# A change to a kernel

A Trainium2 kernel in raw Bass. Each change is traced through the code before it is run; then its result is given, and at the end why.

## The inputs

From the reference program:

~~~python
D_MODEL = 1024
BATCH = 1
SEQ = 256
DEPTH = 2
N_HEADS = 16
HEAD_DIM = D_MODEL // N_HEADS
D_FF = 4 * D_MODEL
N_A_LAYERS = DEPTH // 2
N_B_LAYERS = DEPTH - N_A_LAYERS
MOBA_BLOCK = 256
MOBA_TOPK = 3
MOBA_Q_CHUNK = 16
FOX_Q_BLOCK = 128
RMS_EPS = 1e-6
NEG_INF = -1e30
DEPTH_2 = 1
EXPAND = 2
D_MIX = EXPAND * D_MODEL
D_SSD = D_MIX // 2
D_MLA = D_MIX - D_SSD
SSD_HEAD_DIM = 64
SSD_HEADS = D_SSD // SSD_HEAD_DIM
SSD_GROUPS = 2
SSD_HPG = SSD_HEADS // SSD_GROUPS
SSD_STATE = 128
CONV_WIDTH = 4
CHUNK = 128
MLA_HEADS = 8
QK_NOPE = 64
QK_ROPE = 32
QK_DIM = QK_NOPE + QK_ROPE
V_HEAD = D_MLA // MLA_HEADS
Q_LORA = 384
KV_LORA = 256
ROPE_THETA = 10000.0
Q_BLOCK = 128
D_FF_2 = 2816
N_MOD = 9
EPS = 1e-6
D_CONV = D_SSD + 2 * SSD_GROUPS * SSD_STATE
IN_WIDTHS = (D_SSD, D_SSD, SSD_GROUPS * SSD_STATE, SSD_GROUPS * SSD_STATE,
             SSD_HEADS, Q_LORA, KV_LORA, QK_ROPE)
D_IN_PROJ = sum(IN_WIDTHS)
IN_SPLITS = tuple(int(v) for v in np.cumsum(IN_WIDTHS)[:-1])
def setup_inputs(seed=0):
    out = dict(first_inputs(seed))
    for name, value in second_inputs(seed + 1).items():
        if name != "x":
            out[name + "_2"] = value
    return out
def setup_inputs(seed=0):
    import zlib
    import numpy as np
    out = dict(_drawn_inputs(seed))
    spreads = {}
    factors = {'attn_norm': 8.0,
     'kv_norm': 8.0,
     'mlp_norm': 3.275,
     'final_norm': 2.708,
     'conv_b_2': 7.442,
     'd_skip_2': 7.442,
     'ssd_norm_w_2': 3.302,
     'q_norm_w_2': 8.0,
     'kv_norm_w_2': 3.142,
     'mla_norm_w_2': 3.257,
     'norm_ffn2_2': 3.438}
    for name, (base, spread) in spreads.items():
        noise = np.random.default_rng([zlib.crc32(name.encode()), seed]).standard_normal(out[name].shape)
        drawn = base * np.exp(spread * noise) if base else spread * noise
        out[name] = __import__('jax').numpy.asarray(drawn.astype(out[name].dtype))
    for name, factor in factors.items():
        out[name] = (out[name] * factor).astype(out[name].dtype)
    return out
~~~

## The kernel

This version passes the check below. Parts that the changes do not touch are left out, as marked.

~~~python
import itertools
from contextlib import ExitStack
import numpy as np
import concourse.bass as bass
from concourse import mybir
ALU = mybir.AluOpType
ACT = mybir.ActivationFunctionType
AX_X = mybir.AxisListType.X
F32 = mybir.dt.float32
F32R = mybir.dt.float32r
I32 = mybir.dt.int32
U32 = mybir.dt.uint32
P = 128
S = 256
TT = S // P
D = 1024
CT = D // P
H = 16
DH = D // H
# ... lines 20 to 25 left out
VH = 128
# ... lines 27 to 29 left out
NEG = -1e30
EPS = 1e-6
SEG = S + P
Z0, XBC0, TAIL0 = 0, D, 2560
TAILW = 16 + QL + KVL + ROPE
DT0, CQ0, CKV0, KR0 = 0, 16, 16 + QL, 16 + QL + KVL
UNIT = 2048
AW = UNIT // CT
RING = 3
U_ATT0 = 0
U_V = 3
U_WO0 = U_ATT0 + 12
U_MLP0 = U_WO0 + 4
QK_POS = [0, 1, 2, 7, 8, 9, 10, 11]
QK_BANK = [0, 1, 2, 6, 7, 6, 7, 6]
WOVEN = 10
N_MLP = 2 * F1 // AW
U_ATT1 = U_MLP0 + N_MLP
U_WO1 = U_ATT1 + 12
U_MLP1 = U_WO1 + 4
U_FFN1 = U_MLP1 + N_MLP
N_FFN = 3 * F2 // AW
U_TAIL = U_FFN1 + N_FFN
U_X = [U_TAIL + k for k in (4, 5, 6, 9, 11, 13)]
U_UQ = U_TAIL + 7
U_KV = [U_TAIL + 10, U_TAIL + 12]
U_Z = U_TAIL + 14
U_OUT = U_Z + 4
U_FFN2 = U_OUT + 8
U_END = U_FFN2 + N_FFN
CH1 = F1 // AW
CH2 = F2 // AW
CHUNK0 = {"mlp0": 0, "mlp1": CH1, "ffn1": 2 * CH1, "ffn2": 2 * CH1 + CH2}
MLP_BODY = 3
FFN_BODY = 2
X_BANK = [4, 5, 6, 4, 5, 4]
STAGES = ["attn0", "o0", "mlp0", "kv", "q", "o1", "mlp1", "mix", "lat", "mla", "ssd"]
PAIRS = {s: 3 if s == "lat" else 4 for s in STAGES}
PAIR0 = {s: sum(PAIRS[r] for r in STAGES[:i]) for i, s in enumerate(STAGES)}
TR_STAGES = [s for s in STAGES if s not in ("q", "o0", "o1")]
TR0 = {s: sum(PAIRS[r] for r in TR_STAGES[:i]) for i, s in enumerate(TR_STAGES)}
TR0["q"] = TR0["kv"]
# ... lines 72 to 77 stand in the diff
HALF_GROUPS = [[(4, 8), (0, 4)], [(0, 1), (1, 2), (2, 4), (4, 8)]]
N_GROUPS = 6
N_GAINED = 5
ENTRY = {"ffn1": 0, "ffn2": 1}
PART = {"ffn1": 0, "mix": 1, "ffn2": 2, "out": 3}
ROWS_A = [("attn_norm", 16), ("mlp_norm", 16), ("kv_norm", 8), ("norm_ffn1_2", 8), ("norm_mix_2", 8),
          ("norm_ffn2_2", 8), ("ssd_norm_w_2", 8), ("mla_norm_w_2", 8), ("q_norm_w_2", 3), ("kv_norm_w_2", 2),
          ("c_2", 8), ("conv_b_2", 12)]
ROWS_B = [("b_ada_2", 72), ("conv_w_2", 48)]
COL_A = {n: sum(k for _, k in ROWS_A[:i]) for i, (n, _) in enumerate(ROWS_A)}
COL_B = {n: sum(k for _, k in ROWS_B[:i]) for i, (n, _) in enumerate(ROWS_B)}
NA = sum(k for _, k in ROWS_A)
NB = sum(k for _, k in ROWS_B)
ADA_TILES = 24
ADA_RING = 4
ADA0 = 5
ADA1 = 4
def build(nc, t_in, out):
    g = t_in
    with ExitStack() as ctx:
        def sb(name, shape, dt=F32):
            return ctx.enter_context(nc.sbuf_tensor(name, shape, dt))
        def sem(name):
            return ctx.enter_context(nc.semaphore(name))
        raw = sb("raw", [P, RING, UNIT])
        whi = sb("whi", [P, RING, UNIT], F32R)
        wlo = sb("wlo", [P, RING, UNIT], F32R)
        x = sb("x", [P, TT, D])
        xn = sb("xn", [P, TT, D])
        a2 = sb("a2", [P, CT, 2, S], F32R)
        bh = sb("bh", [P, CT, S], F32R)
        bl = sb("bl", [P, CT, S], F32R)
        hh = sb("hh", [P, MLP_BODY, 2, S], F32R)
        hl = sb("hl", [P, MLP_BODY, 2, S], F32R)
        work = sb("work", [P, 6 * SEG])
        stage = sb("stage", [P, 11264])
        gB = sb("gB", [P, D])
        nB = sb("nB", [P, D])
        ident = sb("ident", [P, P])
        identr = sb("identr", [P, P], F32R)
        maskv = sb("maskv", [P, S])
        maskt = sb("maskt", [P, P], F32R)
# ... lines 120 to 145 left out
        ps = ctx.enter_context(nc.psum_tensor("ps", [P, 8, 512], F32))
# ... lines 147 to 165 left out
        xs = st[:, 4096:6144].rearrange("p (t n) -> p t n", t=TT)
# ... lines 167 to 219 left out
        in_hi = sem("in_hi")
        in_ready = sem("in_ready")
# ... lines 222 to 281 left out
        sp_ln = sem("sp_ln")
        lf_done = sem("lf_done")
        crow_ps = sem("crow_ps")
        row_f = sem("row_f")
        crow_hi = sem("crow_hi")
        crow_done = sem("crow_done")
        wf_hi = sem("wf_hi")
        wf_done = sem("wf_done")
        sel_done = sem("sel_done")
        tok_copied2 = sem("tok_copied2")
        mq_tok2 = sem("mq_tok2")
        mqk_T = sem("mqk_T")
        mqk_copied = sem("mqk_copied")
        mqk_copied2 = sem("mqk_copied2")
        xs_tok2 = sem("xs_tok2")
        qtok_done = sem("qtok_done")
        lat_done = sem("lat_done")
        ssd_in = sem("ssd_in")
        mla_done = sem("mla_done")
        xdt_done = sem("xdt_done")
        tail_act = sem("tail_act")
        tail_dve = sem("tail_dve")
        lat_sq = sem("lat_sq")
        z_done = sem("z_done")
        z_raw = sem("z_raw")
        z_half = sem("z_half")
        krope_done = sem("krope_done")
        mla_act = sem("mla_act")
        ang_done = sem("ang_done")
        trig_done = sem("trig_done")
        al_exp = sem("al_exp")
        mq_tok = sem("mq_tok")
        conv0 = sem("conv0")
        conv_acc = sem("conv_acc")
        conv_out = sem("conv_out")
        xs_T = sem("xs_T")
        xs_tok = sem("xs_tok")
        cb_ps = sem("cb_ps")
        cb_done = sem("cb_done")
        ac_ps = sem("ac_ps")
        ac_done = sem("ac_done")
        row_ps = sem("row_ps")
# ... lines 324 to 329 stand in the diff
        out_ready = sem("out_ready")
        stored = sem("stored")
        def tiles(w):
            return w.rearrange("(c p) n -> p c n", p=P)
        qkv = tiles(g["moba_w_qkv"][0])
        foxq = tiles(g["fox_w_q"][0])
        wo = [tiles(g["w_o"][l]) for l in range(2)]
        wkv = tiles(g["w_kv"])
        up = [tiles(g["w_up"][l]) for l in range(2)]
        down = [tiles(g["w_down"][l]) for l in range(2)]
        ffn = [[tiles(g[f"ffn{k}_w_{m}_2"][0]) for m in ("gate", "up", "down")] for k in (1, 2)]
        win = tiles(g["w_in_2"][0])
        uq = tiles(g["w_uq_2"][0])
        ukv = tiles(g["w_ukv_2"][0])
        wout = tiles(g["w_out_2"][0])
        ada = tiles(g["w_ada_2"][0])
        bhf, blf = (a[:].rearrange("p c n -> p (c n)") for a in (bh, bl))
        def half_view(c0, c1):
            return tmp2[:, c0 // 4, (c0 % 4) * P:(c0 % 4 + c1 - c0) * P].rearrange("p (c n) -> p c n", c=c1 - c0)
        def slot(n):
            return n % RING
        def w_view(buf, s, kn, n):
            return buf[:, s, 0:kn * n].rearrange("p (c n) -> p c n", c=kn)
        def bank(b, n=512):
            return ps[:, b, 0:n]
        def by_c(a):
            return a.rearrange("p (c n) -> p c n", c=2)
        def both(b, half):
            return ps[:, b:b + 2, half * S:half * S + S]
        def banks(b, n):
            return ps[:].rearrange("p b n -> p (b n)")[:, 512 * b:512 * b + n]
        TOK_END = [U_ATT0 + U_V + 4, U_ATT1 + U_V + 4, U_TAIL + 4]
        FIRST_WO = [[(0, 0)], [(1, 0)], [(1, 1)], [(2, 0), (2, 1)], [(3, 0)], [(3, 1)]]
        HALF0 = [0, 2, 3, 5, 8, 11, 14]
        WO_BANK = [[6, 0], [7, 1]]
        O_BANK = [4, 5, 2, 3]
        RES_END = [U_MLP0, U_ATT1, U_MLP1, U_FFN1, U_TAIL, U_FFN2, U_END]
        def up_end(n0, i, j, per, body):
            first = n0 + (1 if per == 2 else 2)
            later = n0 + per * j + (0 if per == 2 else 1)
            return first if isinstance(i, int) and i == 0 and j == 0 else i * (per * body) + later
        def qk_half(m, odd):
# ... lines 372 to 396 left out
        def _(sp):
# ... lines 398 to 407 left out
            def d_units(n0, w, k0, count, cols):
                for u in range(count):
                    load(n0 + u, slot(n0 + u), w[:, k0 + 2 * u:k0 + 2 * u + 2, cols])
# ... lines 411 to 459 left out
            def attention(n0, wq, wk, k0, wv, v0):
                for m, u in enumerate(QK_POS):
                    if u == U_V + 4:
                        d_units(n0 + U_V, wv, 0, 4, slice(v0, v0 + D))
# ... lines 464 to 478 left out
            d_units(U_TAIL, win, 0, 4, slice(TAIL0, TAIL0 + TAILW))
# ... lines 480 to 495 left out
            d_units(U_OUT, wout, CT, 4, slice(0, D))
            d_units(U_OUT + 4, wout, 0, 4, slice(0, D))
            swiglu(U_FFN2, 1)
            sp.wait_ge(y_ready, 4)
# ... lines 500 to 505 left out
        def _(pool):
            G = nc.gpsimd
            n = [0]
            def link(ins):
                n[0] += 1
                ins.then_inc(pstep, 1)
                pool.wait_ge(pstep, n[0])
# ... lines 513 to 528 left out
            one = slice(DH, DH + 1)
# ... lines 530 to 560 left out
        def _(act):
# ... lines 562 to 588 left out
            def split_half(v, first_done):
                n = done[0]
                s, half = slot(n), UNIT // 2
                cols = slice(v * half, (v + 1) * half)
# ... lines 593 to 595 left out
                A.activation(whi[:, s, cols], raw[:, s, cols], ACT.Copy).then_inc(w_hi if v else first_done, 1)
# ... lines 597 to 604 left out
            def gained(stage_name, dst, gain, shift=None, npairs=4, bank_of=TBANK, ntiles=CT, first=0):
                for j in range(first, npairs):
                    act.wait_ge(tr_done, TR0[stage_name] + j + 1)
                    if stage_name == "q":
                        act.wait_ge(in_ready, PAIR0["kv"] + j + 1)
                    n = min(2, ntiles - 2 * j)
                    for q in range(n):
# ... lines 612 to 616 left out
                        else:
                            if j >= 2 and q == 0:
                                act.wait_ge(in_ready, PAIR0[stage_name] + j - 1)
# ... lines 620 to 628 left out
            def part_squares(b, t):
                for v in range(2):
                    cols = slice(512 * v, 512 * v + 512)
                    ins = part_square(b, t, v)
                    if b == 0:
                        act.wait_ge(xg_part, 2 * t + v + 1)
                        ins = A.activation(fscr[:, 4 + 2 * t + v], xn[:, t, cols], ACT.Square, scale=D ** -0.5,
# ... lines 636 to 648 left out
            def part_square(b, t, v):
                cols = slice(512 * v, 512 * v + 512)
                act.wait_ge(x_part, 4 * b + 2 * t + v + 1)
                return A.activation(fscr[:, 2 * t + v] if b == 0 else xn[:, t, cols], x[:, t, cols], ACT.Square,
                                    scale=D ** -0.5, accum_out=sums[:, 2 * t + v:2 * t + v + 1])
            def entry(stage_name, gain, shift):
                b, k = PART[stage_name], ENTRY[stage_name]
                def squares(v):
                    cols = slice(512 * v, 512 * v + 512)
                    ins = part_square(b, 1, v)
                    if b == 0:
                        act.wait_ge(xg_part, 3 + v)
                        ins = A.activation(fscr[:, 6 + v], xn[:, 1, cols], ACT.Square, scale=D ** -0.5,
# ... lines 662 to 699 left out
            def part_norm(b, ahead=None):
                root_table()
                for t in range(TT):
# ... lines 703 to 711 left out
                    cols = slice(512 * t, D)
                    A.activation(xn[:, t, cols], x[:, t, cols], ACT.Copy,
                                 scale=newt[:, 2, t:t + 1]).then_inc(xn_act, 1)
            def plain(h0, j, dst):
                act.wait_ge(pv_done, h0 + 4 * (j + 1))
                A.activation(dst, by_c(bank(4 + j % 2)), ACT.Copy).then_inc(in_hi, 1)
# ... lines 718 to 726 left out
            def p_copy(hg, h):
# ... lines 728 to 730 left out
                A.activation(pt[:, h % 2], bank(2 + h % 2, SEG), ACT.Copy).then_inc(p_copied, 1)
            def w_copy(hg, h):
# ... lines 733 to 735 left out
                A.activation(pt4[:, h % 4], bank(2 + h % 2, SEG), ACT.Copy).then_inc(p_copied, 1)
            def mla_heads(h0, scale):
                for h in range(HM):
                    head_exp(h0 + h, h, lambda b: bank(b, SEG), scale)
# ... lines 740 to 762 left out
            def block_heads(n0, h0, att):
                def p_exp(h):
                    head_exp(h0 + h, h, lambda b: bank(b, SEG), DH ** -0.5)
# ... lines 766 to 783 left out
            def chunk(cs, used_units, b, silu, buf, between=None):
# ... lines 785 to 789 left out
                if silu:
                    A.activation(hr, bank(b), ACT.Silu).then_inc(gated, 1)
# ... lines 792 to 795 left out
                else:
                    A.activation(hr, bank(b), ACT.Relu).then_inc(gated, 1)
# ... lines 798 to 880 left out
            col = lambda tab, cols, name, off=0: (lambda c: tab[:, cols[name] + off + c:cols[name] + off + c + 1])
# ... lines 882 to 923 left out
            gained("q", bh, col(vA, COL_A, "attn_norm", CT))
# ... lines 925 to 965 left out
            gained("lat", bh, lambda c: (vA[:, COL_A["q_norm_w_2"] + c:COL_A["q_norm_w_2"] + c + 1]),
# ... lines 967 to 983 left out
            kv_copy(1)
            splits(U_Z + 1)
            conv_silu(4)
            conv_tap0(5)
            splits(U_Z + 2)
            act.wait_ge(xs_T, 1)
            act.wait_ge(krope_done, 1)
            A.activation(xs[:, 0], banks(0, D), ACT.Copy).then_inc(xs_tok, 1)
            conv_silu(5)
            splits(U_Z + 3)
            act.wait_ge(w_used, U_Z + 2)
            A.activation(z[:, :, 0:512], ps[:, 6:8], ACT.Silu).then_inc(z_done, 1)
            act.wait_ge(mqk_T, 2)
            for b in range(4):
                ins = A.activation(qTm[0:QK, 2 * b:2 * b + 2], ps[0:QK, b].rearrange("p (h n) -> p h n", h=2), ACT.Copy)
            ins.then_inc(mqk_copied, 1)
            splits(U_OUT)
            mla_heads(2 * H, QK ** -0.5)
            for k, (lo, hi) in enumerate(O_PARTS):
                if k:
                    act.wait_ge(mla_sq, k)
                for t in range(TT):
                    act.wait_ge(o_ready, 2 * k + t + 1)
                    ins = A.activation(sq_scratch[:, t, 0:(hi - lo) * VH], xn[:, t, lo * VH:hi * VH], ACT.Square,
                                       accum_out=sums[:, 2 * k + t:2 * k + t + 1])
                ins.then_inc(mla_sq, 1)
            act.wait_ge(row_f, 2)
            A.activation(rowc[0:H], rowf[0:H], ACT.Copy).then_inc(crow_hi, 1)
            act.wait_ge(r_ready, 3)
            A.activation(xn[:, 1], xn[:, 1], ACT.Copy, scale=newt[:, 2, 1:2]).then_inc(mla_act, 1)
            def mla_gain(c):
                act.wait_ge(tr_done, TR0["mla"] + c // 2 + 1)
                w = COL_A["mla_norm_w_2"] + c
                ins = A.activation(bh[:, c], ps[:, MLA_BANK[c // 2], (c % 2) * S:(c % 2 + 1) * S], ACT.Copy,
                                   scale=vA[:, w:w + 1])
                if c % 2:
                    ins.then_inc(in_hi, 1)
            act.wait_ge(ac_done, 1)
            for h in range(H):
                act.wait_ge(row_ps, h + 1)
                if h >= 2:
                    act.wait_ge(dec_m, h - 1)
# ... lines 1026 to 1033 stand in the diff
            for t in range(TT):
                act.wait_ge(y_ready, t + 1)
                for gr in range(2):
                    ins = A.activation(xn[:, t, 512 * gr:512 * gr + 512], xs[:, t, 512 * gr:512 * gr + 512],
                                       ACT.Square, accum_out=sums[:, 2 * t + gr:2 * t + gr + 1])
                ins.then_inc(ssd_sq, 1)
            splits(U_OUT + 4)
            gained("ssd", ah, col(vA, COL_A, "ssd_norm_w_2"))
            splits(U_FFN2 - 1)
            act.wait_ge(w_used, U_OUT + 4)
            spare_split()
            entry("ffn2", *mod(2))
            gate_copy(2, 0.5)
            swiglu(U_FFN2, CHUNK0["ffn2"])
            root_table()
            for t in range(TT):
                part_squares(PART["out"], t)
                root(PART["out"], t)
                act.wait_ge(r_part, 2 * PART["out"] + t + 1)
                act.wait_ge(pre_out, t + 1)
                A.activation(x[:, t, 0:512], hs if t == 0 else hr, ACT.Copy, scale=newt[:, 2, t:t + 1]).then_inc(out_act, 1)
                act.wait_ge(out_act, t + 1)
                act.dma_start(out[0, t * P:(t + 1) * P, 0:512], x[:, t, 0:512]).then_inc(stored, 16)
        @block.vector
        def _(dve):
            V = nc.vector
            n = [0]
            done = [0]
            def link(ins):
                n[0] += 1
                ins.then_inc(dstep, 1)
                dve.wait_ge(dstep, n[0])
            def split(u, s, size=UNIT):
                if isinstance(u, int):
                    dve.wait_ge(w_hi, u + 1)
                else:
                    dve.wait_ge(w_hi, u[1] * 6 + (u[0] + 1))
                V.tensor_tensor(wlo[:, s, 0:size], raw[:, s, 0:size], whi[:, s, 0:size].bitcast(F32),
                                ALU.subtract).then_inc(w_lo, 1)
            def splits(upto):
                while done[0] <= upto:
                    split(done[0], slot(done[0]), unit_size(done[0]))
# ... lines 1076 to 1082 left out
            def up_split(k, v):
                u = done[0]
                s, half = slot(u), UNIT // 2
                cols = slice(v * half, (v + 1) * half)
# ... lines 1087 to 1090 left out
                V.tensor_tensor(wlo[:, s, cols], raw[:, s, cols], whi[:, s, cols].bitcast(F32),
# ... lines 1092 to 1094 left out
            def rstd(cols, width, ready=None):
                m = newt[:, 0, 0:cols]
                link(V.tensor_scalar(m, sums[:, 0:cols], 1.0 / width, EPS, ALU.mult, ALU.add))
                return rsqrt(cols, ready)
            def rsqrt(cols, ready=None):
                m, guess, y, p = (newt[:, k, 0:cols] for k in range(4))
# ... lines 1101 to 1125 left out
            def gained(stage_name, hi, lo, gain, shift=None, npairs=4, bank_of=TBANK, ntiles=CT, first=0):
                for j in range(first, npairs):
                    dve.wait_ge(in_hi, PAIR0[stage_name] + j + 1)
# ... lines 1129 to 1140 left out
                    ins.then_inc(in_ready, 1)
            def token_group(e, t, i):
                c0, c1 = HALF_GROUPS[t][i]
                tt = slice(t * P, t * P + P)
# ... lines 1145 to 1175 left out
            def half_split(t):
                tt = slice(t * P, t * P + P)
# ... lines 1178 to 1180 left out
            def plain(stage_name, j, hi, lo):
                dve.wait_ge(in_hi, PAIR0[stage_name] + j + 1)
                V.tensor_tensor(lo, by_c(bank(4 + j % 2)), hi.bitcast(F32), ALU.subtract).then_inc(in_ready, 1)
# ... lines 1184 to 1212 left out
            def block_heads(n0, h0, att, stage_name):
                scale = DH ** -0.5
                def p_max(h):
                    dve.wait_ge(scored, h0 + h + 1)
                    head_max(h0 + h, h, bank(h % 2, SEG), scale)
# ... lines 1218 to 1246 left out
            def mla_heads(h0, scale):
                for h in range(HM):
                    dve.wait_ge(scored, h0 + h + 1)
                    head_max(h0 + h, h, bank(h % 2, SEG), scale)
# ... lines 1251 to 1275 left out
            def residual(idx, t, v):
# ... lines 1277 to 1281 left out
                V.tensor_tensor(xv, xv, bank(WO_BANK[t][v]), ALU.add).then_inc(x_ready if v else x_half, 1)
# ... lines 1283 to 1288 left out
            def scaled_residual_halves(idx, k):
                for t in range(TT):
                    residual_wait(idx, t)
                    for v, done_ in ((0, x_half), (1, x_ready)):
                        xv = x[:, t, v * 512:v * 512 + 512]
                        V.scalar_tensor_tensor(xv, bank(2 * t + v), rsq[:, k, t:t + 1], xv,
# ... lines 1295 to 1318 left out
            def gained_part(idx, k, t, v):
                cols = slice(v * 512, v * 512 + 512)
                part_wait(idx, t, v)
                V.scalar_tensor_tensor(x[:, t, cols], bank(2 * t + v), rsq[:, k, t:t + 1], x[:, t, cols],
                                       ALU.mult, ALU.add).then_inc(x_part, 1)
                dve.wait_ge(x_part, 2 * t + v + 1)
                V.tensor_tensor(xn[:, t, cols], x[:, t, cols], nB[:, cols], ALU.mult).then_inc(xg_part, 1)
# ... lines 1326 to 1358 left out
            def gated_part(idx, b, t, halves=(0, 1)):
                for v in halves:
                    cols = slice(v * 512, v * 512 + 512)
                    part_wait(idx, t, v)
                    link(V.tensor_tensor(xn[:, t, cols], gB[:, cols], bank(2 * t + v), ALU.mult))
                    V.tensor_tensor(x[:, t, cols], x[:, t, cols], xn[:, t, cols], ALU.add).then_inc(x_part, 1)
# ... lines 1365 to 1372 left out
            def first_product(e, t, cs):
                cols = slice(t * S, (t + 1) * S)
# ... lines 1375 to 1378 left out
                V.tensor_tensor(hs[:, cols], hr[:, cols], ps[:, 4 + t, S:2 * S], ALU.mult).then_inc(h_sq if t else sq_half, 1)
            def first_low(e, t, cs):
                tt = slice(t * P, (t + 1) * P)
# ... lines 1382 to 1388 left out
            def chunk(cs, b, silu, buf, between=None):
# ... lines 1390 to 1392 left out
                if silu:
                    V.tensor_tensor(hs, hr, bank(b + 1), ALU.mult).then_inc(h_sq, 1)
# ... lines 1395 to 1563 left out
            V.tensor_copy(vA[:, 0:na], bank(1, na)).then_inc(vecs, 1)
# ... lines 1565 to 1602 left out
            gained("q", bh, bl, gcol("attn_norm", CT))
# ... lines 1604 to 1610 left out
            link(V.tensor_tensor(by_t(sm[:, 0]), by_t(bank(3, TT * H)), hb[:, 0:1].to_broadcast([P, TT, H]), ALU.add))
# ... lines 1612 to 1660 left out
            gained("lat", bh, bl, gcol("q_norm_w_2"), npairs=3, bank_of=[0, 1, 2], ntiles=5)
# ... lines 1662 to 1719 left out
            dve.wait_ge(xs_T, 1)
            dve.wait_ge(krope_done, 1)
            V.tensor_copy(xs[:, 1], banks(2, D)).then_inc(xs_tok2, 1)
            splits(U_Z + 2)
            splits(U_Z + 3)
            dve.wait_ge(mqk_T, 1)
            for b in range(4):
                ins = V.tensor_copy(kTm[b // 2][0:QK, 2 * (b % 2):2 * (b % 2) + 2],
                                    ps[0:QK, b].rearrange("p (h n) -> p h n", h=2))
            ins.then_inc(mqk_copied2, 1)
            dve.wait_ge(xs_tok, 1)
            dve.wait_ge(xs_tok2, 1)
            def by_head(a):
                return a.rearrange("p (h n) -> p h n", h=H)
            for t in range(TT):
                ins = V.tensor_tensor(by_head(xdt[:, t]), by_head(xs[:, t]),
                                      by_t(sm[:, 5])[:, t].unsqueeze(2).to_broadcast([P, H, DH]), ALU.mult)
            ins.then_inc(xdt_done, 1)
            dve.wait_ge(xdt_done, 1)
            for t in range(TT):
                ins = V.tensor_tensor(by_head(xs[:, t]), by_head(xs[:, t]),
                                hb[:, 3].unsqueeze(2).to_broadcast([P, H, DH]), ALU.mult)
            link(ins)
            splits(U_OUT)
            mla_heads(2 * H, QK ** -0.5)
            dve.wait_ge(ac_ps, 1)
            V.tensor_copy(rowf[0:H, 0:S], ps[0:H, 3, 0:S])
            V.tensor_copy(rowf[0:H, S:SEG], ps[0:H, 3, P:S]).then_inc(row_f, 1)
            V.tensor_scalar(sm[:, 7], bank(2, TT * H), -1.0, None, ALU.mult).then_inc(ac_done, 1)
            dve.wait_ge(mla_sq, 2)
            link(V.tensor_tensor(sums[:, 0:2], sums[:, 0:2], sums[:, 2:4], ALU.add))
            dve.wait_ge(mla_sq, 3)
            link(V.tensor_tensor(sums[:, 0:2], sums[:, 0:2], sums[:, 4:6], ALU.add))
            r = rstd(2, D, r_ready)
            V.tensor_scalar(xn[:, 0], xn[:, 0], r[:, 0:1], None, ALU.mult).then_inc(mla_done, 1)
            rows_lo(1)
            dve.wait_ge(cb_ps, 1)
            for gr in range(2):
                ins = V.tensor_copy(cb[:, gr], bank(gr, SEG))
            ins.then_inc(cb_done, 1)
            dve.wait_ge(w_used, U_Z + 4)
# ... lines 1761 to 1769 stand in the diff
                ins = V.scalar_tensor_tensor(bl[:, c], ps[:, MLA_BANK[c // 2], (c % 2) * S:(c % 2 + 1) * S],
                                             gcol("mla_norm_w_2")(c), bh[:, c].bitcast(F32), ALU.mult, ALU.subtract)
                if c % 2:
                    ins.then_inc(in_ready, 1)
            for h in range(H):
                dve.wait_ge(dec_exp, h + 1)
# ... lines 1776 to 1792 stand in the diff
                for gr in range(2):
                    half = xs[:, t, 512 * gr:512 * gr + 512]
                    ins = V.tensor_scalar(half, half, r[:, 2 * t + gr:2 * t + gr + 1], None, ALU.mult)
                ins.then_inc(y_ready, 1)
            splits(U_OUT + 4)
            gained("ssd", ah, al, gcol("ssd_norm_w_2"))
            splits(U_FFN2 - 1)
            spare_split()
            entry(PART["ffn2"], 1, lambda t, v: gated_part(5, PART["ffn2"], t, (v,)), *mod(2))
            swiglu(U_FFN2, CHUNK0["ffn2"])
            dve.wait_ge(gate_done, 3)
            dve.wait_ge(nb_landed, 32)
            def scaled_out(t):
                V.scalar_tensor_tensor(x[:, t, 512:D], x[:, t, 512:D], newt[:, 2, t:t + 1], nB[:, 512:D],
                                       ALU.mult, ALU.mult).then_inc(out_ready, 1)
            gated_part(6, PART["out"], 0)
            dve.wait_ge(x_part, 4 * PART["out"] + 1)
            V.tensor_tensor(hs, x[:, 0, 0:512], nB[:, 0:512], ALU.mult).then_inc(pre_out, 1)
            part_rstd(PART["out"], 0)
            gated_part(6, PART["out"], 1, halves=(0,))
            scaled_out(0)
            gated_part(6, PART["out"], 1, halves=(1,))
            dve.wait_ge(x_part, 4 * PART["out"] + 3)
            V.tensor_tensor(hr, x[:, 1, 0:512], nB[:, 0:512], ALU.mult).then_inc(pre_out, 1)
            part_rstd(PART["out"], 1)
            scaled_out(1)
        @block.tensor
        def _(pe):
            T = nc.tensor
            def unit_wait(n):
                if isinstance(n, int):
                    pe.wait_ge(w_lo, n + 1)
                else:
                    pe.wait_ge(w_lo, n[1] * 6 + (n[0] + 1))
            def a_unit(n, s, b, xh, xl, stage_name=None):
                wh, wl = w_view(whi, s, CT, AW), w_view(wlo, s, CT, AW)
                outs = [ps[:, b, m * S:(m + 1) * S] for m in range(AW // P)]
                step = CT // 2 if stage_name == "attn0" else CT
                for c0 in range(0, CT, step):
                    if stage_name == "attn0" and c0 == 0:
                        pe.wait_ge(first_hi, 1)
                    else:
                        pe.wait_ge(w_hi, n + 1)
                    for c in range(c0, c0 + step):
                        if stage_name and c % 2 == 0:
                            pe.wait_ge(in_ready, PAIR0[stage_name] + c // 2 + 1)
# ... lines 1839 to 1851 left out
            def entry_unit(n, s, b, xh, xl, stage_name, within=None):
                unit_wait(n)
                wh, wl = w_view(whi, s, CT, AW), w_view(wlo, s, CT, AW)
                for c in range(CT):
                    if c % 2 == 0:
                        pe.wait_ge(in_ready, PAIR0[stage_name] + c // 2 + 1)
# ... lines 1858 to 1866 left out
            def first_half_units(n, e, within):
                tt, gate_o, up_o = slice(0, P), ps[:, 4, 0:S], ps[:, 4, S:2 * S]
                wh, wl = w_view(whi, slot(n + 1), CT, AW), w_view(wlo, slot(n + 1), CT, AW)
                unit_wait(n)
                for i, (c0, c1) in enumerate(HALF_GROUPS[0]):
                    pe.wait_ge(half_ready, N_GROUPS * e + i + 1)
                    for c in range(c0, c1):
                        T.matmul(gate_o, ah[:, c, tt], bh[:, c], start=(i == 0 and c == c0), stop=False)
                        T.matmul(gate_o, ah[:, c, tt], bl[:, c], start=False, stop=False)
                        T.matmul(gate_o, al[:, c, tt], bh[:, c], start=False, stop=(i == 1 and c == c1 - 1))
# ... lines 1877 to 1889 left out
            def second_half_units(n, e):
                tt, gate_o, up_o = slice(P, 2 * P), ps[:, 5, 0:S], ps[:, 5, S:2 * S]
                wh, wl = w_view(whi, slot(n + 1), CT, AW), w_view(wlo, slot(n + 1), CT, AW)
                for i, (c0, c1) in enumerate(HALF_GROUPS[1]):
                    pe.wait_ge(half_ready, N_GROUPS * e + len(HALF_GROUPS[0]) + i + 1)
                    for c in range(c0, c1):
                        T.matmul(gate_o, ah[:, c, tt], bh[:, c], start=(c == 0), stop=False)
                        T.matmul(gate_o, ah[:, c, tt], bl[:, c], start=False, stop=False)
                        gate_ins = T.matmul(gate_o, al[:, c, tt], bh[:, c], start=False, stop=False)
# ... lines 1899 to 1916 left out
            def last_d_unit(n, s, xh, xl, c0):
                unit_wait(n)
                wh, wl = w_view(whi, s, 2, D), w_view(wlo, s, 2, D)
                for t in range(TT):
                    tt = slice(t * P, (t + 1) * P)
# ... lines 1922 to 1967 left out
            def d_unit(n, s, b0, kn, width, xh, xl, c0, first, last, stage_name=None, per_t=2, halves=None):
                if halves is None:
                    unit_wait(n)
                wh, wl = w_view(whi, s, kn, width), w_view(wlo, s, kn, width)
                for k in range(kn):
                    c = c0 + k
                    if halves is not None:
                        if k == 0:
                            pe.wait_ge(down_lo, halves)
                        else:
                            unit_wait(n)
                    if stage_name and c % 2 == 0:
                        pe.wait_ge(in_ready, PAIR0[stage_name] + c // 2 + 1)
                    for t in range(TT):
                        tt = slice(t * P, (t + 1) * P)
                        outs = [(ps[:, b0 + per_t * t + v // 512, 0:min(512, width - v)], v, min(v + 512, width))
                                for v in range(0, width, 512)]
                        for o, v, e in outs:
                            T.matmul(o, xh[:, c, tt], wh[:, k, v:e], start=(first and k == 0), stop=False)
                        for o, v, e in outs:
                            T.matmul(o, xh[:, c, tt], wl[:, k, v:e], start=False, stop=False)
                        for o, v, e in outs:
                            ins = T.matmul(o, xl[:, c, tt], wh[:, k, v:e], start=False, stop=(last and k == kn - 1))
                ins.then_inc(w_used, 1)
            def d_units(n0, count, b0, xh, xl, stage_name=None, width=D, start=True):
                for u in range(count):
                    d_unit(n0 + u, slot(n0 + u), b0, 2, width, xh, xl, 2 * u, start and u == 0, u == count - 1,
# ... lines 1995 to 2037 left out
            def mla_heads(h0):
# ... lines 2039 to 2045 left out
                def values(h):
                    pe.wait_ge(p_copied, h0 + h + 1)
                    half, hc = divmod(h, HM // 2)
                    if h == 0:
                        pe.wait_ge(z_done, 1)
                    elif hc == 0:
                        pe.wait_ge(z_raw, 1)
                    cols = slice(hc * VH, (hc + 1) * VH)
                    pth = pt[:, h % 2]
                    v = [vm[:, t, h * VH:(h + 1) * VH] for t in range(TT)]
                    o = [ps[:, 6 - 2 * half + t, cols] for t in range(TT)]
# ... lines 2057 to 2069 left out
            def wo_part(n, t, v, c, first, last):
                wh, wl = w_view(whi, slot(n), 4, 512), w_view(wlo, slot(n), 4, 512)
                tt = slice(t * P, (t + 1) * P)
                xh, xl = (hh[:, c // 2, c % 2, tt], hl[:, c // 2, c % 2, tt]) if c < 6 else (ah[:, c, tt], al[:, c, tt])
                o = bank(WO_BANK[t][v])
# ... lines 2075 to 2077 left out
            def block_heads(n0, h0, att, stage_name, qh, ql):
# ... lines 2079 to 2093 left out
                def values(h):
                    pe.wait_ge(p_copied, h0 + h + 2)
                    if h >= 8 and h % 4 == 0:
                        pe.wait_ge(in_ready, PAIR0[stage_name] + h // 4 - 1)
# ... lines 2098 to 2118 left out
                d_unit(n0 + U_V + 3, slot(n0 + U_V + 3), 4, 2, D, ah, al, 6, False, True)
                for h in range(H):
# ... lines 2121 to 2128 left out
                    else:
                        if h == WOVEN:
                            weights_T(h)
                            unit_wait(n0 + 12)
                            pe.wait_ge(in_ready, PAIR0[stage_name] + 1)
# ... lines 2134 to 2136 left out
                        for c, t in FIRST_WO[h - WOVEN]:
                            if c % 2 == 0 and t == 0:
                                pe.wait_ge(in_ready, PAIR0[stage_name] + c // 2 + 1)
# ... lines 2140 to 2150 left out
            def pair_score(h):
                o = bank(h % 2, SEG)
# ... lines 2153 to 2155 left out
            def mla_score(h):
                o = bank(h % 2, SEG)
# ... lines 2158 to 2192 left out
            def wo_units(n0, stage_name, j):
# ... lines 2194 to 2198 left out
                for t in range(TT):
                    for v in range(2):
# ... lines 2201 to 2204 left out
                        for c in range(4, 8):
                            if t == 0 and v == 0 and c % 2 == 0:
                                pe.wait_ge(in_ready, PAIR0[stage_name] + c // 2 + 1)
                            ins = wo_part(n0 + 2 + v, t, v, c, False, c == 7)
                        ins.then_inc(half_done if t == 0 else w_used, 1)
            def wide_unit(n, s, b):
                unit_wait(n)
                wh, wl = w_view(whi, s, CT, AW), w_view(wlo, s, CT, AW)
                for m in range(AW // P):
                    for c in range(CT):
                        T.matmul(bank(b + m), wh[:, c, m * P:(m + 1) * P], a2[:, c].rearrange("p k n -> p (k n)"),
                                 start=(c == 0), stop=False)
                    for c in range(CT):
                        ins = T.matmul(bank(b + m, S), wl[:, c, m * P:(m + 1) * P], ah[:, c], start=False,
                                       stop=(c == CT - 1))
                ins.then_inc(w_used, 1)
            def mlp(n0, c0, stage_name, b0, nb):
# ... lines 2222 to 2230 left out
                def body(i):
                    st_ = isinstance(i, int)
                    for j in range(MLP_BODY):
# ... lines 2234 to 2248 left out
                        d_unit(u + 1 if st_ else (u + 1, i), slot(u + 1), 0, 2, D, hh[:, j], hl[:, j], 0,
# ... lines 2250 to 2262 left out
            def swiglu(n0, c0, stage_name, gates):
# ... lines 2264 to 2273 left out
                def body(i):
                    st_ = isinstance(i, int)
                    for j in range(FFN_BODY):
# ... lines 2277 to 2295 left out
                        d_unit(u + 2 if st_ else (u + 2, i), slot(u + 2), 0, 2, D, hh[:, j], hl[:, j], 0,
# ... lines 2297 to 2324 left out
            for u in range(3):
                d_unit(U_ATT0 + U_V + u, slot(U_ATT0 + U_V + u), 4, 2, D, ah, al, 2 * u, u == 0, False)
# ... lines 2327 to 2332 left out
            for c in range(CT):
                if c % 2 == 0:
                    pe.wait_ge(in_ready, PAIR0["kv"] + c // 2 + 1)
# ... lines 2336 to 2342 left out
            a_unit(U_ATT1 + 1, slot(U_ATT1 + 1), QK_BANK[1], bh, bl, "q")
# ... lines 2344 to 2348 left out
            for u in range(3):
# ... lines 2350 to 2354 left out
                d_unit(U_ATT1 + U_V + u, slot(U_ATT1 + U_V + u), 4, 2, D, ah, al, 2 * u, u == 0, False)
            pe.wait_ge(krow_landed, 16)
            block_heads(U_ATT1, H, 1, "o1", bh, bl)
# ... lines 2358 to 2360 left out
            def tail_half(t):
                tt = slice(t * P, (t + 1) * P)
# ... lines 2363 to 2389 left out
            pe.wait_ge(in_ready, PAIR0["mix"] + 1)
            tail_half(1).then_inc(w_used, 1)
            for u in range(1, 4):
                d_unit(U_TAIL + u, slot(U_TAIL + u), 0, 2, TAILW, ah, al, 2 * u, False, u == 3, "mix")
# ... lines 2394 to 2397 left out
            def z_unit(u):
# ... lines 2399 to 2401 left out
                d_unit(U_Z + u, slot(U_Z + u), 6 - 2 * v, 4, 512, ah, al, 4 * k, k == 0, k == 1, per_t=1)
            def z_part(u, t, o, first, last):
                n, c0 = U_Z + u, 4 * (u % 2)
                wh, wl = w_view(whi, slot(n), 4, 512), w_view(wlo, slot(n), 4, 512)
                tt = slice(t * P, (t + 1) * P)
# ... lines 2407 to 2423 left out
            pe.wait_ge(in_ready, PAIR0["lat"] + 3)
            d_unit(U_UQ, slot(U_UQ), 0, 2, 768, bh, bl, 0, True, False)
            d_unit(U_UQ + 1, slot(U_UQ + 1), 0, 1, 768, bh, bl, 2, False, True)
# ... lines 2427 to 2429 left out
            d_unit(U_KV[0], slot(U_KV[0]), 0, 2, 768, bh, bl, 3, True, True)
# ... lines 2431 to 2433 left out
            d_unit(U_KV[1], slot(U_KV[1]), 0, 2, 768, bh, bl, 3, True, True)
# ... lines 2435 to 2454 left out
            z_part(2, 0, bank(4), True, False)
            z_part(2, 1, bank(5), True, True).then_inc(w_used, 1)
# ... lines 2457 to 2460 left out
            z_part(3, 0, bank(4), False, True).then_inc(z_half, 1)
            mla_heads(2 * H)
            pe.wait_ge(ssd_in, 1)
            a = sm[:, 6].rearrange("p (t h) -> p t h", t=TT)
            T.matmul(ps[:, 2, 0:H], cum[:, 0:P], a[:, 0], start=True, stop=True)
            T.matmul(ps[:, 2, H:2 * H], cum[:, P:S], a[:, 0], start=True, stop=False)
            T.matmul(ps[:, 2, H:2 * H], cum[:, 0:P], a[:, 1], start=False, stop=True)
            T.matmul(ps[0:H, 3, 0:S], a[:, 0], cum[:], start=True, stop=False)
            T.matmul(ps[0:H, 3, P:S], a[:, 1], cum[:, 0:P], start=False, stop=True).then_inc(ac_ps, 1)
            pe.wait_ge(conv_out, 6)
            for gr in range(2):
                b_g, c_g = bc[:, gr], bc[:, 2 + gr]
                T.matmul(ps[:, gr, 0:S], b_g[:, 0:P], c_g, start=True, stop=True)
                ins = T.matmul(ps[:, gr, S:SEG], b_g[:, P:S], c_g[:, P:S], start=True, stop=True)
            ins.then_inc(cb_ps, 1)
            pe.wait_ge(o_ready, 4)
            z_part(3, 1, bank(4), True, True).then_inc(w_used, 1)
            gate_rows(1, (5, 6))
            pe.wait_ge(crow_done, 1)
            pe.wait_ge(cb_done, 1)
            pe.wait_ge(sel_done, 1)
            def decay_rows(h):
                if h >= 2:
                    pe.wait_ge(dec_exp, h - 1)
                o = bank(h % 2, SEG)
                T.matmul(o, selr[:, h:h + 1].to_broadcast([P, P]), rowc[:], start=True, stop=False)
                T.matmul(outer_blocks(o), identr[:], maskt[:].unsqueeze(1).to_broadcast([P, 2, P]), start=False,
                         stop=True).then_inc(row_ps, 1)
            for h in range(2):
                decay_rows(h)
            pe.wait_ge(row_f, 2)
            pe.wait_ge(z_raw, 2)
            transposes(xn, [(mla_done, 1), (mla_act, 1)], MLA_BANK)
            pe.wait_ge(xdt_done, 1)
            for h in range(H):
                if h + 2 < H:
                    decay_rows(h + 2)
                pe.wait_ge(dec_m, h + 1)
                half, hc = divmod(h, 8)
                if h == 0:
                    pe.wait_ge(gate_done, 2)
                elif hc == 0:
                    pe.wait_ge(in_ready, PAIR0["mla"] + 2)
                cols = slice(hc * DH, (hc + 1) * DH)
                m_, v = pb[:, h % 2], [xdt[:, t, h * DH:(h + 1) * DH] for t in range(TT)]
# ... lines 2506 to 2516 stand in the diff
            swiglu(U_FFN2, CHUNK0["ffn2"], "ffn2", 3)
_INS = ["x", "attn_norm", "moba_w_qkv", "fox_w_q", "w_o", "kv_norm", "w_kv", "w_f", "b_f", "mlp_norm", "w_up",
        "w_down", "final_norm", "c_2", "positions_2", "w_ada_2", "b_ada_2", "norm_ffn1_2", "ffn1_w_gate_2",
        "ffn1_w_up_2", "ffn1_w_down_2", "norm_mix_2", "w_in_2", "conv_w_2", "conv_b_2", "dt_bias_2", "a_log_2",
        "d_skip_2", "ssd_norm_w_2", "q_norm_w_2", "w_uq_2", "kv_norm_w_2", "w_ukv_2", "mla_norm_w_2", "w_out_2",
        "norm_ffn2_2", "ffn2_w_gate_2", "ffn2_w_up_2", "ffn2_w_down_2", "norm_final_2"]
_OUTS = [((1, S, D), "float32")]
def kernel(**inputs):
    import numpy as _np
    import concourse.bacc as _bacc
    from concourse import mybir as _mybir
    from concourse.bass_utils import run_bass_kernel_spmd as _run
    nc = _bacc.Bacc("TRN2", target_bir_lowering=False, num_devices=1)
    arrays, args = {}, {}
    for name in _INS:
        a = _np.ascontiguousarray(inputs[name])
        arrays[f"in_{name}_dram"] = a
        args[name] = nc.dram_tensor(f"in_{name}_dram", a.shape, _mybir.dt.from_np(a.dtype), kind="ExternalInput").ap()
    shape, dtype = _OUTS[0]
    out = nc.dram_tensor("out_0_dram", shape, _mybir.dt.from_np(_np.dtype(dtype)), kind="ExternalOutput").ap()
    build(nc, args, out)
    r = _run(nc, [arrays], core_ids=[0])
    return r.results[0]["out_0_dram"]
~~~

## The check

Each version is built for the chip and then run in the instruction-level simulator with its race detector on. The run must end, and the outputs must be finite and agree with the reference within bounds. A version can fail by a data race, a semaphore race, a deadlock, NaN or inf, wrong values, a read of memory that it has not written, or a refusal by the build. The simulator fills memory that was never written with NaN and refuses most reads of bytes that still belong to an earlier tile.

## Change 1, to the kernel above

~~~diff
--- before.py
+++ after.py
@@ -72,6 +72,8 @@
 NORMS = ["attn0", "mlp0", "kv", "mlp1", "final", "ffn1", "mix", "ffn2", "out"]
 TBANK = [4, 6, 5, 7]
 MLA_BANK = [4, 7, 2, 3]
+GAIN_HEAD = [1, 2, 4, 6, 8, 10, 12, 14]
+LOW_HEAD = [2, 3, 5, 7, 9, 11, 13, 15]
 O_PARTS = [(0, 4), (4, 7), (7, 8)]
 Y_BANK = [[5, 6], [4, 7]]
 HALF_BANK = [[6, 7], [2, 3]]
@@ -324,6 +326,7 @@
         dec_exp = sem("dec_exp")
         dec_m = sem("dec_m")
         y_done = sem("y_done")
+        y_added = sem("y_added")
         y_ready = sem("y_ready")
         ssd_sq = sem("ssd_sq")
         mla_sq = sem("mla_sq")
@@ -1026,8 +1029,8 @@
                 b = h % 2
                 A.activation(tb[:, b, 0:S], bank(b, S), ACT.Exp, bias=nac[:, 0, h:h + 1])
                 A.activation(tb[:, b, S:SEG], ps[:, b, S:SEG], ACT.Exp, bias=nac[:, 1, h:h + 1]).then_inc(dec_exp, 1)
-                if 1 <= h <= CT:
-                    mla_gain(h - 1)
+                if h in GAIN_HEAD:
+                    mla_gain(GAIN_HEAD.index(h))
             splits(U_OUT + 2)
             act.wait_ge(z_raw, 2)
             A.activation(z[:, :, 512:D], z[:, :, 512:D], ACT.Silu).then_inc(z_done, 1)
@@ -1761,9 +1764,12 @@
             dve.wait_ge(z_raw, 1)
             V.tensor_tensor(z[:, 1, 512:D], z[:, 1, 512:D], bank(4), ALU.add).then_inc(z_raw, 1)
             gate_copy(1, 1.0)
-            def add_half(t, v):
+            def add_in(t, v):
                 cols = slice(512 * v, 512 * v + 512)
-                link(V.tensor_tensor(xs[:, t, cols], xs[:, t, cols], bank(Y_BANK[v][t]), ALU.add))
+                V.tensor_tensor(xs[:, t, cols], xs[:, t, cols], bank(Y_BANK[v][t]), ALU.add).then_inc(y_added, 1)
+            def gate_in(t, v):
+                dve.wait_ge(y_added, 2 * v + t + 1)
+                cols = slice(512 * v, 512 * v + 512)
                 return V.tensor_tensor(xs[:, t, cols], xs[:, t, cols], z[:, t, cols], ALU.mult)
             def mla_low(c):
                 dve.wait_ge(in_hi, PAIR0["mla"] + c // 2 + 1)
@@ -1776,17 +1782,19 @@
                 if h >= 2:
                     dve.wait_ge(y_done, h - 1)
                 V.tensor_tensor(pb[:, h % 2], tb[:, h % 2], cb[:, h // CT], ALU.mult).then_inc(dec_m, 1)
-                if 3 <= h < 3 + CT:
-                    mla_low(h - 3)
-                if h in (11, 13):
-                    if h == 11:
-                        dve.wait_ge(z_done, 1)
-                    add_half((h - 11) // 2, 0)
+                if h in LOW_HEAD:
+                    mla_low(LOW_HEAD.index(h))
+                if h in (10, 12):
+                    add_in((h - 10) // 2, 0)
             splits(U_OUT + 2)
+            dve.wait_ge(z_done, 1)
+            for t in range(TT):
+                gate_in(t, 0)
             dve.wait_ge(y_done, H)
             dve.wait_ge(z_done, 2)
             for t in range(TT):
-                add_half(t, 1).then_inc(y_ready, 1)
+                add_in(t, 1)
+                gate_in(t, 1).then_inc(y_ready, 1)
             dve.wait_ge(ssd_sq, 2)
             r = rstd(4, 512)
             for t in range(TT):
@@ -2506,11 +2514,10 @@
                 T.matmul(ps[:, Y_BANK[half][0], cols], m_[:, 0:P], v[0], start=True, stop=True)
                 T.matmul(ps[:, Y_BANK[half][1], cols], m_[:, P:S], v[0], start=True, stop=False)
                 T.matmul(ps[:, Y_BANK[half][1], cols], m_[:, S:SEG], v[1], start=False, stop=True).then_inc(y_done, 1)
-            pe.wait_ge(in_ready, PAIR0["mla"] + 4)
             for u in range(3):
-                d_unit(U_OUT + u, slot(U_OUT + u), 0, 2, D, bh, bl, 2 * u, u == 0, False)
+                d_unit(U_OUT + u, slot(U_OUT + u), 0, 2, D, bh, bl, 2 * u, u == 0, False, "mla")
             transposes(xs, [(y_ready, TT + t + 1) for t in range(TT)])
-            d_unit(U_OUT + 3, slot(U_OUT + 3), 0, 2, D, bh, bl, 6, False, False)
+            d_unit(U_OUT + 3, slot(U_OUT + 3), 0, 2, D, bh, bl, 6, False, False, "mla")
             d_unit(U_OUT + 4, slot(U_OUT + 4), 0, 2, D, ah, al, 0, False, False, "ssd")
             last_units([(U_OUT + 5 + q, ah, al, 2 + 2 * q) for q in range(3)],
                        [(in_ready, PAIR0["ssd"] + 2 + q) for q in range(3)], lambda: token_T(1, 0))
~~~

### Trace

1. The diff, hunk by hunk.
- Constants: `GAIN_HEAD` and `LOW_HEAD` set the heads at which the MLA gain and low parts run.
- Semaphore: `y_added` is new.
- ScalarE: `mla_gain(c)` moves from heads 1..8 to heads 1,2,4,...,14. It reads PSUM `MLA_BANK` = 4,7,2,3 and writes `bh`; odd `c` raises `in_hi`.
- VectorE helpers: `add_half` becomes `add_in` (adds a `Y_BANK` bank into `xs`, raises `y_added`) and `gate_in` (waits, multiplies by `z`).
- VectorE loop: `mla_low` moves from heads 3..10 to heads 2,3,5,...,15; the v=0 adds move to heads 10 and 12; the v=0 gates follow `splits(U_OUT + 2)`.
- TensorE: `pe.wait_ge(in_ready, PAIR0["mla"] + 4)` is removed; the four `d_unit` calls on `bh`, `bl` gain the stage name `"mla"`.

2. Does the new gain/low schedule deadlock? VectorE at head h waits `dec_exp` h+1 and `y_done` h-1, multiplies (raising `dec_m` to h+1), then runs its low. ScalarE at head h waits `row_ps` h+1 and `dec_m` h-1.
- First: `mla_low(0)` at head 2 needs `in_hi` pair 0, from `mla_gain(1)` at ScalarE head 2. That head needs `dec_m` 1 and `row_ps` 3; both precede.
- Middle: `mla_low(2)` at head 5 needs `mla_gain(3)` at ScalarE head 6, which needs `dec_m` 5 and `row_ps` 7. VectorE has already reached `dec_m` 6. `decay_rows(6)` is issued at TensorE trip 4 after `dec_exp` 5.
- `mla_low(4)` at head 9 needs `mla_gain(5)` at ScalarE head 10: `dec_m` 9, `row_ps` 11. `decay_rows(10)` stands before the h=8 wait on `in_ready` +2, and that wait needs only `mla_low(3)` at head 7.
- Last: `mla_low(6)` at head 13 needs `mla_gain(7)` at ScalarE head 14: `dec_m` 13, `row_ps` 15. `decay_rows(14)` is at trip 12, which needs earlier `dec_m` values only. `mla_low(7)` at head 15 then finds `in_hi` pair 3 met.
No cycle appears.

3. Are banks 4 and 7 free for the second half of y? At h=8 TensorE waits `in_ready` `PAIR0["mla"] + 2`. Pair 0 is bank 4 and pair 1 is bank 7; the second increment follows `mla_low(3)` at head 7, and that low waited `in_hi` for its ScalarE reads. The wait covers both readers, so the first y matmul into `Y_BANK[1]` = [4,7] is ordered.

4. Do the split adds and gates keep their order? `add_in(0,0)` at head 10 follows `y_done` 9, so heads 0..7 are complete in banks 5 and 6; head 12 follows `y_done` 11. `y_added` becomes 1, 2, then 3 and 4 for v=1. `gate_in(t, v)` waits 2v+t+1: 1, 2, 3, 4, in the order of issue on the one raising engine. `z_done` 1 is waited before the v=0 gates, `z_done` 2 before the v=1 ones. `y_ready` is raised by `gate_in(t, 1)`. ScalarE squares both halves of `xs[:, t]` after `y_ready` t+1; the v=0 gates are earlier on VectorE's strict FIFO queue. That part closes.

5. What went with the removed TensorE wait? `in_ready` +4 is raised by `mla_low(7)`, the last read of pair 3. It protected two things: `bh`/`bl` as operands, and the banks that the reads come from. `bh`/`bl` first: `if stage_name and c % 2 == 0: pe.wait_ge(in_ready, PAIR0[stage_name] + c // 2 + 1)` gives +1 for c=0,1, +2 for c=2,3, +3 for c=4,5, +4 for c=6,7. Each pair is complete before it is a matmul operand. The operand side is covered.

6. The bank side. `d_unit(U_OUT + u, slot(U_OUT + u), 0, 2, D, ...)` has b0=0, per_t=2, width 1024. Its outputs are `ps[:, b0 + per_t * t + v // 512]`: t=0 banks 0 and 1, t=1 banks 2 and 3. For u=0, c=0, the only waits are `w_lo` U_OUT+1 (VectorE's `splits(U_OUT)`, before the head loop) and `in_ready` +1 (after `mla_low(1)`, head 3). After t=0's six matmuls, t=1 writes banks 2 and 3 with `start=True`.
Pairs 2 and 3 of the transposed `xn` lie in exactly banks 2 and 3. `mla_low(c)` reads `ps[:, MLA_BANK[c // 2], ...]`: c=4,5 from bank 2, c=6,7 from bank 3. Does the y loop order those reads anyway?

7. TensorE's last y trip, h=15, waits `dec_m` 16. On VectorE, `dec_m` 16 is raised by the head-15 `tensor_tensor` into `pb`. Reads issued before it are `mla_low(4)` head 9, `mla_low(5)` head 11 and `mla_low(6)` head 13; the FIFO engine finishes them first. The ScalarE reads also close: `mla_gain(7)` at ScalarE head 14 precedes `dec_exp` 16, which precedes `dec_m` 16.
`mla_low(7)` is left. `LOW_HEAD[7]` is 15, and in that trip the multiply with `.then_inc(dec_m, 1)` stands before `mla_low(LOW_HEAD.index(h))`. So `mla_low(7)` is issued after the increment that releases TensorE.

8. Does any later TensorE wait catch it? Between y of h=15 and the bank 3 write stand only `w_lo` U_OUT+1 and `in_ready` +1, both met long before. The first wait that includes `mla_low(7)` is +4 at c=6, in `U_OUT + 3`, after three units have written bank 3. VectorE's read of `ps[:, 3, S:2*S]` on 128 partitions and TensorE's write of `ps[:, 3, 0:512]` have no ordering edge. The Trainium skill's PSUM page states that two engines on one bank and quadrant at once is a collision, and that PSUM is to be guarded by bank and quadrant. If the read is late, c=7's low part is also taken from projection sums.

9. How close in time? TensorE has three y matmuls and six 512-column t=0 matmuls before bank 3, so the read may well finish first and the values may come out right. That is scheduling luck; no semaphore states it. Previously all eight lows ended by head 10 and the removed wait named the eighth.

10. Other places: banks 0 and 1 held the last decay rows, read by ScalarE before `dec_exp` 16, hence before `dec_m` 16. `U_OUT + 3` waits +4 after the `xs` transposes, which depend only on `y_ready`; VectorE reaches that past `mla_low(7)`, so no cycle. The new names use legal VectorE operands with one PSUM input each.

11. Weighing: the schedule, the `y_added` counts and the operand waits all hold. The one fault is on every schedule: the bank 3 write of `U_OUT` at t=1 is unordered with `mla_low(7)`. The forecast is a reported data race on PSUM bank 3; wrong values would follow only if the read runs late.

Verdict before the run: it fails with a data race (chance of passing: 5 in 100).

### Result

The version failed with a data race.

~~~text
PsumBankConflict: PSUM bank conflict (core 0): PE WRITE(ps) and the earlier DVE READ(ps) both use PSUM bank 3, partitions 0-31, and nothing orders them: the earlier instruction is DVE instruction #1073 and engine PE is only synchronized with DVE instructions through #1072.
Prior Instruction I-4307 : DVE TensorScalarPtr wait:S[in_hi]>=39 out=[dt.float32r@bl_set+1792:[[2048, 128], [1, 256]]] in=[dt.float32@ps_set+1792:[[4096, 128], [1, 256]], dt.float32@vA_set+79:[[105, 128], [1, 1]], dt.float32@bh_set+1792:[[2048, 128], [1, 256]]] op0=AluOpType.mult reverse0=False op1=AluOpType.subtract reverse1=False apply_transpose=False is_tensor_scalar_addr=False is_scalar_tensor_tensor=True is_tensor_tensor_scan=False negate_second_output=False  update:S[in_ready]++1
Current Instruction I-9449 :  PE Matmult out=[dt.float32@ps_set+1536:[[4096, 128], [1, 512]]] in=[dt.float32r@whi_set+512:[[6144, 128], [1, 512]], dt.float32r@bh_set+128:[[2048, 128], [1, 128]]] start_tensor_calc=True stop_tensor_calc=False tile_size=(128, 128) tile_position=(0, 0) 
~~~

## Trying a fix

Steps 7 and 8 found it: DVE #1073, writing `bl_set+1792` (c=7), is `mla_low(7)`; #1072 raises `dec_m` 16. PE's write at `ps_set+1536` opens bank 3. Setting the last `LOW_HEAD` entry to 14 puts the read before that increment and keeps the removed wait removed.

~~~diff
--- before.py
+++ after.py
@@ -74,5 +74,5 @@
 MLA_BANK = [4, 7, 2, 3]
 GAIN_HEAD = [1, 2, 4, 6, 8, 10, 12, 14]
-LOW_HEAD = [2, 3, 5, 7, 9, 11, 13, 15]
+LOW_HEAD = [2, 3, 5, 7, 9, 11, 13, 14]
 O_PARTS = [(0, 4), (4, 7), (7, 8)]
 Y_BANK = [[5, 6], [4, 7]]
~~~

The `dec_m` 16 wait now covers every low part, so no VectorE read of banks 2 or 3 remains unordered with `U_OUT`. The risk is a deadlock at head 14, but `mla_low(6)` at head 13 already waits for the same `in_hi` count, and `mla_gain(7)` needs `dec_m` 13, `row_ps` 15 and the `tr_done` count that `mla_gain(6)` has already waited for. Counts are unchanged. A fault hidden behind the first remains possible, mainly in left-out lines. Chance of passing: 91 in 100.

The patched version passed the check.

The run confirms that moving `LOW_HEAD[7]` to 14 orders the bank 3 read before `dec_m` 16, and that the move builds no deadlock; the patched version was not run on a chip. It cures the fault with no added wait. It gives up only the last low's place in trip 15. The bank order now rests on the head table, so a later entry of 15 would reopen it.

## Why change 1 failed

The deciding rule, in the message and the Trainium skill's PSUM page, is that two engines on one bank and quadrant must be ordered. Before the change, the deleted `pe.wait_ge(in_ready, PAIR0["mla"] + 4)` named the eighth low and so protected bank 3. On a chip that page gives an error and wrong data if the accesses coincide; an early read escapes only by timing.

The trace in hindsight. The forecast was right, and step 7 decided it. The patched version bears it out, since moving that one low ahead of the last `dec_m` increment was enough.

Step 8 is false at "The first wait that includes `mla_low(7)` is +4 at c=6": the `unit_wait` of `U_OUT + 1` comes first, since VectorE raises that `w_lo` in `splits(U_OUT + 2)`, which stands after the head loop and so after that low. It still follows the bank 3 writes of `U_OUT`, one unit and not three, so the fault stands.

Step 9's "six 512-column t=0 matmuls before bank 3" leaves one out: the t=1 bank 2 matmul comes first, so seven separate it from the y matmuls. The result settles the missing edge, not how a chip would time it.

Step 10 is false at "with one PSUM input each" for `gate_in`, which reads `xs` and `z` and no `bank`. `add_in` has one such input, so the limit that the step checks is still kept.

To carry over. When one wait on a finished stage is replaced by per-operand waits, check whether it also guarded memory about to be overwritten, PSUM banks included. If it did, some remaining wait must cover the last reader; an increment issued before that read does not.
